# A change to a kernel

A Trainium2 kernel in Tile. Each change is traced through the code before it is run; then its result is given, and at the end why.

## The inputs

From the reference program:

~~~python
D_MODEL = 1024
BATCH = 1
SEQ = 256
DEPTH = 2
GRID_W = 64
CTX_LEN = 256
N_MIXERS = 2
N_A = (DEPTH + 1) // 2
N_B = DEPTH // 2
MLA_HEADS = 8
QK_NOPE = 128
QK_ROPE = 64
V_DIM = 128
QK_DIM = QK_NOPE + QK_ROPE
Q_LORA = 384
KV_LORA = 256
ROPE_THETA = 10000.0
Q_BLOCK = 128
GM_CHUNK = 128
GM_GROUPS = 8
GM_HALF = 2 * D_MODEL
GM_GROUP_DIM = GM_HALF // GM_GROUPS
FFN_HIDDEN = 4 * D_MODEL
N_MOD = 6
EPS = 1e-6
REL_BUCKETS = 32
REL_MAX_EXACT = 16
REL_MAX_DIST = 128
ATTN_HEADS = 8
GLA_HEADS = 4
GLA_DK = 64
GLA_DV = 128
GLA_RANK = 16
GLA_TAU = 16.0
GLA_CHUNK = 64
SWA_HEADS = ATTN_HEADS
SWA_KV_HEADS = 2
SWA_DH = 64
SWA_WINDOW = 128
MOBA_HEADS = ATTN_HEADS
MOBA_KV_HEADS = 2
MOBA_DH = 128
MOBA_BLOCK = 256
MOBA_TOPK = 3
MOBA_Q_CHUNK = 32
A_WIDTH = GLA_HEADS * GLA_DV
B_WIDTH = SWA_HEADS * SWA_DH
C_WIDTH = MOBA_HEADS * MOBA_DH
EVEN_WIDTH = A_WIDTH + B_WIDTH
EVEN_COLS = 2832
ODD_SPLITS = (C_WIDTH, MOBA_KV_HEADS * MOBA_DH, MOBA_KV_HEADS * MOBA_DH, C_WIDTH)
def setup_inputs(seed=0):
    out = dict(first_inputs(seed))
    for name, value in second_inputs(seed + 1).items():
        if name != "x":
            out[name + "_2"] = value
    return out
def setup_inputs(seed=0):
    import zlib
    import numpy as np
    out = dict(_drawn_inputs(seed))
    spreads = {}
    factors = {'ctx': 2.887,
     'norm_mix_g': 2.79,
     'mla_q_a_norm': 8.0,
     'mla_kv_a_norm': 8.0,
     'mla_q_norm': 8.0,
     'mla_k_norm': 8.0,
     'gm_ln_g': 4.91,
     'gm_ln_b': 8.0,
     'gm_bs': 4.926,
     'norm_gain_2': 3.822,
     'final_gain_2': 2.902,
     'rel_bias_2': 3.108,
     'gla_b_up_2': 3.451,
     'gla_norm_gain_2': 8.0,
     'swa_sinks_2': 8.0}
    for name, (base, spread) in spreads.items():
        noise = np.random.default_rng([zlib.crc32(name.encode()), seed]).standard_normal(out[name].shape)
        drawn = base * np.exp(spread * noise) if base else spread * noise
        out[name] = __import__('jax').numpy.asarray(drawn.astype(out[name].dtype))
    for name, factor in factors.items():
        out[name] = (out[name] * factor).astype(out[name].dtype)
    return out
~~~

## The kernel

This version passes the check below. Parts that the changes do not touch are left out, as marked.

~~~python
import math
from contextlib import ExitStack
import numpy as np
import concourse.bass as bass
import concourse.tile as tile
from concourse import mybir
from concourse._compat import with_exitstack
from concourse.masks import make_identity
F32 = mybir.dt.float32
F32R = mybir.dt.float32r
I32 = mybir.dt.int32
BF16 = mybir.dt.bfloat16
AF = mybir.ActivationFunctionType
ALU = mybir.AluOpType
AX = mybir.AxisListType
PSUM = bass.MemoryType.PSUM
DRAM = bass.MemoryType.DRAM
P = 128
D = 1024
S = 256
EPS = 1e-6
SLOT = 1024
N_RAW = 5
N_SPLIT = 6
AHEAD = 3
NB = 384
RS_MAGIC = -551520641.0
RS_A, RS_B, RS_C, RS_M = -2.668206250168118, 3.2009214969751634, -6.9879606582847655, 0.14064561923549743
class Stream:
    def __init__(self, nc, raw, hi, lo):
        self.nc, self.raw, self.hi, self.lo = nc, raw, hi, lo
        self.items = []
        self.n_dma = 0
        self.n_prep = 0
        self.parts = {}
        self.raws = {}
        self.order = []
        self.n_get = 0
        self.dma_limit = 1 << 30
        self.ahead = AHEAD
    def weight(self, ap, a, b):
        self.items.append(("w", ap, a, b))
        self.order.append(len(self.items) - 1)
    def action(self, ap, a, b, fn):
        self.items.append(("a", ap, a, b, fn))
    def raw_item(self, ap, a, b, fn):
        self.items.append(("a", ap, a, b, fn))
    def _dma(self):
        i = self.n_dma
        if i >= len(self.items):
            raise IndexError
        it = self.items[i]
        t = self.raw.tile([P, SLOT], F32, name="raw", tag="raw")
        v = t[:, :it[2] * it[3]].rearrange("p (a b) -> p a b", a=it[2])
        self.nc.sync.dma_start(out=v, in_=it[1])
        self.raws[i] = (t, v)
        self.n_dma += 1
    def _prep(self):
# ... lines 59 to 64 left out
        if it[0] == "w":
            hi = self.hi.tile([P, SLOT], F32R, name="whi", tag="whi")
            lo = self.lo.tile([P, SLOT], F32R, name="wlo", tag="wlo")
# ... lines 68 to 76 left out
    def start(self):
        while self.n_dma < min(len(self.items), self.dma_limit, N_RAW):
            self._dma()
    def upto(self, i):
        while self.n_prep <= min(i, len(self.items) - 1):
            self._prep()
    def get(self, held=0):
        w = self.n_get
        self.n_get += 1
        i = self.order[w]
        first = self.order[w - held]
        last = min(w + self.ahead, len(self.order) - 1, w - held + N_SPLIT - 1)
        self.upto(i)
        self.upto(min(self.order[last], self.dma_limit - 1))
        return self.parts.pop(i)
@with_exitstack
def fused_kernel(ctx: ExitStack, tc: tile.TileContext, a, out):
    nc = tc.nc
    pe, act, dve, pool = nc.tensor, nc.scalar, nc.vector, nc.gpsimd
    const = ctx.enter_context(tc.tile_pool(name="const", bufs=1))
    keep = ctx.enter_context(tc.tile_pool(name="keep", bufs=1))
    rawp = ctx.enter_context(tc.tile_pool(name="rawp", bufs=N_RAW))
    hip = ctx.enter_context(tc.tile_pool(name="hip", bufs=N_SPLIT))
    lop = ctx.enter_context(tc.tile_pool(name="lop", bufs=N_SPLIT))
    sm = ctx.enter_context(tc.tile_pool(name="sm", bufs=2))
    accp = ctx.enter_context(tc.tile_pool(name="accp", bufs=3, space=PSUM))
    wkp = ctx.enter_context(tc.tile_pool(name="wkp", bufs=4, space=PSUM))
    stp = ctx.enter_context(tc.tile_pool(name="stp", bufs=1, space=PSUM))
    dram = ctx.enter_context(tc.tile_pool(name="dram", bufs=1, space=DRAM))
    def acc():
        return accp.tile([P, 512], F32, name="acc", tag="acc")
    def wk():
        return wkp.tile([P, 512], F32, name="wk", tag="wk")
    def small(n, name, dt=F32):
        return sm.tile([P, n], dt, name=name, tag=name)
    def mm(o, l, r, start, stop_):
        pe.matmul(o, l, r, start=start, stop=stop_)
    def mm3(o, l, r, start, stop_):
        mm(o, l[0], r[0], start, False)
        mm(o, l[0], r[1], False, False)
        mm(o, l[1], r[0], False, stop_)
    def split(src, hi, lo):
        act.activation(out=hi, in_=src, func=AF.Copy)
        dve.tensor_tensor(out=lo, in0=src, in1=hi.bitcast(F32), op=ALU.subtract)
    def stt(o, i0, sc, i1, op0, op1, **kw):
        dve.scalar_tensor_tensor(out=o, in0=i0, scalar=sc, in1=i1, op0=op0, op1=op1, **kw)
    def tt(o, i0, i1, op):
        dve.tensor_tensor(out=o, in0=i0, in1=i1, op=op)
    def ts(o, i, s1, s2, op0, op1):
        dve.tensor_scalar(out=o, in0=i, scalar1=s1, scalar2=s2, op0=op0, op1=op1)
    def ts1(o, i, s1, op0):
        dve.tensor_scalar(out=o, in0=i, scalar1=s1, scalar2=None, op0=op0)
    def rsqrt(o, ss, n, inv, mul=1.0, pool_=None):
        pool_ = pool_ or sm
        v = pool_.tile([P, n], F32, name="rv", tag=f"rv{n > 16}")
        t = pool_.tile([P, n], F32, name="rt", tag=f"rt{n > 16}")
        y = pool_.tile([P, n], I32, name="ry", tag=f"ry{n > 16}")
# ... lines 134 to 137 left out
        def w():
            if n == 1:
                stt(t, yf, v, yf, ALU.mult, ALU.mult)
            else:
                tt(t, yf, yf, ALU.mult)
                tt(t, t, v, ALU.mult)
# ... lines 144 to 148 left out
    def rsqrt_pool(o, ss, n, inv, mul=1.0):
        def op(o_, i, s1, s2=None, op0=ALU.add, op1=None):
            if s2 is None:
                pool.tensor_scalar(out=o_, in0=i, scalar1=s1, scalar2=None, op0=op0)
            else:
                pool.tensor_scalar(out=o_, in0=i, scalar1=s1, scalar2=s2, op0=op0, op1=op1)
        def mul_(o_, i, j):
            pool.tensor_tensor(out=o_, in0=i, in1=j, op=ALU.mult)
# ... lines 157 to 172 left out
    def gained_split(o, g, hi, lo):
        act.activation(out=hi, in_=o, func=AF.Copy, scale=g)
        stt(lo, o, g, hi.bitcast(F32), ALU.mult, ALU.subtract)
    def square_sum(src, dst):
        j = sm.tile([P, D], BF16, name="junk", tag="junk", bufs=1)
        n = src.shape[-1]
        act.activation(out=j[:, :n], in_=src, func=AF.Square, accum_out=dst)
    cc = const.tile([P, 8, 32], F32, name="cc")
    pool.memset(cc, 0.0)
    craw = const.tile([P, 2, 8], F32, name="craw")
# ... lines 183 to 185 left out
    ident = const.tile([P, P], F32, name="ident")
    make_identity(nc, ident)
    ones = const.tile([P, P], F32, name="ones")
    pool.memset(ones, 1.0)
    sel = const.tile([P, 2], F32, name="sel")
    dve.tensor_reduce(out=sel, in_=ident.rearrange("p (q r) -> p r q", q=4)[:, 0:2, :], axis=AX.X, op=ALU.add)
    xT = keep.tile([P, 8, S], F32, name="xT")
    VEC = [[("ada_b", 96), ("norm_mix_g", 16)],
# ... lines 194 to 197 left out
    def columns(i, pool_, eng):
        n = sum(g[1] for g in VEC[i])
        rows = pool_.tile([n, P], F32, name=f"rows{i}")
        r = 0
        for nm, cnt in VEC[i]:
# ... lines 203 to 211 left out
        def finish():
            o = wk()
            pe.transpose(o[:, 0:n], rows, ident[0:n, 0:n])
            c = const.tile([P, n], F32, name=f"vcol{i}")
            act.activation(out=c, in_=o[:, 0:n], func=AF.Copy)
            r = 0
            for nm, cnt in VEC[i]:
                col[nm] = c[:, r:r + cnt]
                r += cnt
        return finish
    st = Stream(nc, rawp, hip, lop)
    def cols(w, k0, kn, c0, cn):
        return w[k0 * P:(k0 + kn) * P, c0:c0 + cn].rearrange("(k p) n -> p k n", p=P)
# ... lines 225 to 228 left out
    def ada_mac(i, chunk, j):
        def fn(v):
            if j == 0:
                if len(ada_pending) > 1:
                    ada_drain(1)
                t = keep.tile([P, D], F32, name="adaacc", tag="adaacc", bufs=2)
                ada_acc[i, chunk] = t
                ts1(t, v[:, 0, :], cc[:, 0, 0:1], ALU.mult)
            else:
                t = ada_acc[i, chunk]
                stt(t, v[:, 0, :], cc[:, j, 0:1], t, ALU.mult, ALU.add)
            if j == 7:
                ada_pending.append((i, chunk))
        return fn
    def ada_drain(n=99):
        while ada_pending and n > 0:
            n -= 1
            i, chunk = ada_pending.pop(0)
            t = ada_acc.pop((i, chunk))
            o = wk()
            for k in range(8):
                mm(o[:, k:k + 1], t[:, k * P:(k + 1) * P], ones[:, 0:1], True, True)
            c = const.tile([P, 8], F32, name=f"mod{i}_{chunk}")
# ... lines 252 to 255 left out
    def ada_need(i, *chunks):
        while any((i, c) not in mod for c in chunks):
            if ada_pending:
                ada_drain(1)
            else:
                st.upto(st.n_prep)
    def ada_items(lst):
        r = []
        for i, chunk in lst:
            for j in range(8):
                r.append(("a", adw[i][:, j:j + 1, chunk * D:(chunk + 1) * D], 1, D, ada_mac(i, chunk, j)))
        return r
    def add(weights, extra=()):
        e = ada_items(extra)
        n, done = len(weights), 0
        for i, w in enumerate(weights):
            while done < len(e) and done * n <= i * len(e):
                st.items.append(e[done])
                done += 1
            st.weight(*w)
        for x in e[done:]:
            st.items.append(x)
    def grid(w, rows, c0, c1, kt=4, cn=256):
        return [(cols(w, k, kt, c, cn), kt, cn) for c in range(c0, c1, cn) for k in range(0, rows // P, kt)]
    add([(cols(a["mla_wkv_a"][0], k2, 2, 0, 320), 2, 320) for k2 in range(0, 8, 2)])
    add([(cols(a["mla_wq_a"][0], k2, 2, 0, 384), 2, 384) for k2 in range(0, 8, 2)])
# ... lines 282 to 289 left out
    add(w1[:4])
    st.action(a["gm_ws"][0].rearrange("g p q -> p g q"), 8, P, lambda v: gm_weights(v))
    st.action(a["gm_bs"][0:1].rearrange("o g p -> o (g p)").to_broadcast([P, D]).unsqueeze(1), 1, D, lambda v: gm_bias(v))
    add(w1[4:], [(0, 5), (1, 0)])
    add(grid(a["ffn_w2"][0], 4096, 0, D), [(1, 1)])
# ... lines 295 to 299 left out
    bscr = dram.tile([8, 2 * NB], F32, name="bscr")
    for i, off in enumerate((NB, P, 0)):
        src = bass.AP(tensor=bscr.tensor, offset=bscr.offset + off, ap=[[1, P], [2 * NB, 8], [1, P]])
        st.action(src, 8, P, lambda v, i=i: bias_tile(i, v))
    add(w1[8:], [(1, 5)])
    add(grid(a["ffn_w2"][1], 4096, 0, D))
    we, wd = a["w_in_even_2"][0], a["w_in_odd_2"][0]
    AV, AG, AD = (512, 352), (1216, 336), (864, 352)
    def nat(w, c0, cn):
        return [(cols(w, k, 2, c0, cn), 2, cn) for k in range(0, 8, 2)]
    def pair(w, c0):
        return grid(w, D, c0, c0 + 256)
    def halves(w, order):
        return [(cols(w, 2 * k, 2, c, 512), 2, 512) for c in (0, 512) for k in order]
    EV_ORDER, OD_ORDER = (2, 0, 1, 3), (0, 1, 2, 3)
    add(nat(we, *AD) + pair(we, 2064) + pair(we, 1552) + pair(we, 2320) + pair(we, 256) + pair(we, 0) + pair(we, 1808)
        + nat(we, *AV) + nat(we, *AG) + pair(we, 2576))
    add(halves(a["w_out_even_2"][0], EV_ORDER))
    add(pair(wd, 1280) + pair(wd, 1024))
    for i in range(4):
        add(pair(wd, i * 256) + pair(wd, 1536 + i * 256))
    add(halves(a["w_out_odd_2"][0], OD_ORDER))
    gm = {}
    def gm_weights(v):
        both = late.tile([P, 24, P], F32, name="mixing", tag="tables")
        wsT, gm["bias"] = both[:, 0:8], both[:, 8:24]
        gm["wsT"] = wsT
        gm["rows"] = []
# ... lines 328 to 336 left out
    def gm_bias(v):
        b = gm["bias"]
        for c in range(16):
            g = c // 2
            stt(b[:, c], gm["rows"][g // 4][:, g % 4 * P:(g % 4 + 1) * P], col["gm_ln_b"][:, c:c + 1],
                v[:, 0, g * P:(g + 1) * P], ALU.mult, ALU.add)
    def bias_tile(i, v):
        if i == 0:
            gm["btile"] = late.tile([P, 24, P], F32, name="btile", tag="tables").rearrange("p (i h) k -> p i h k", i=3)
        for h4 in range(2):
            o = wk()
            mm(o, gm["flip"], v[:, h4 * 4:h4 * 4 + 4].rearrange("p h k -> p (h k)"), True, True)
            act.activation(out=gm["btile"][:, i, h4 * 4:h4 * 4 + 4].rearrange("p h k -> p (h k)"), in_=o, func=AF.Copy)
    def bias_rows(fp):
        rel = late.tile([33, 8], F32, name="rel")
        pool.memset(rel, -1e30)
        pool.dma_start(out=rel[0:32, :], in_=a["rel_bias_2"])
        gm["flip"] = late.tile([P, P], F32, name="flip")
        pool.dma_start(out=gm["flip"], in_=a["flip"])
        for i in range(2):
            tab = fp.tile([P, 512], F32, name="relu", tag="relu")[0:33, 0:NB]
# ... lines 358 to 360 left out
            brow = fp.tile([P, 512], F32, name="sq", tag="sq")[0:8, 0:NB]
            act.activation(out=brow, in_=o[0:8, 0:NB], func=AF.Copy)
            pool.dma_start(out=bscr[:, i * NB:(i + 1) * NB], in_=brow)
    def finish_tile(k, ps, g, nstat, by_col=False):
        xk = xT[:, k, :]
        if g is not None:
            stt(xk, ps, g[:, k:k + 1], xk, ALU.mult, ALU.add)
        else:
            tt(xk, xk, ps, ALU.add)
        sq = sm.tile([P, S], F32, name="sqx", tag="sqx")
        act.activation(out=sq, in_=xk, func=AF.Square)
        if by_col:
            for t in range(2):
                mm(nstat[:, t * 8 + k:t * 8 + k + 1], sq[:, t * P:(t + 1) * P], ones[:, 0:1], True, True)
        else:
            mm(nstat[:, 0:S], ones, sq, k == 0, k == 7)
    def new_stat():
        return stp.tile([P, 512], F32, name="stat", tag="stat")
    def out_proj(kt, rhs, finish):
        for j in range(4):
            y = [acc(), acc()]
            for b in range(kt // 4):
                w = st.get()
                for i in range(2):
                    c = slice(i * P, (i + 1) * P)
                    for k in range(4):
                        kk = b * 4 + k
                        mm3(y[i][:, 0:S], (w[0][:, k, c], w[1][:, k, c]), rhs(kk), kk == 0, kk == kt - 1)
            for i in range(2):
                finish(2 * j + i, y[i][:, 0:S])
    def out_halves(order, rhs, finish):
        for j in range(2):
            y = [acc(), acc(), acc(), wk()]
            for n, kp in enumerate(order):
                w = st.get()
                for i in range(4):
                    c = slice(i * P, (i + 1) * P)
                    for k in range(2):
                        mm3(y[i][:, 0:S], (w[0][:, k, c], w[1][:, k, c]), rhs(2 * kp + k), n == 0 and k == 0,
                            n == 3 and k == 1)
            for i in range(4):
                finish(4 * j + i, y[i][:, 0:S])
    def modulated(stat, scale, shift, hT):
        rb = sm.tile([P, S], F32, name="rstd", tag="rstd", bufs=1)
        rsqrt(rb, stat[:, 0:S], S, 1.0 / D)
        for k in range(8):
            t = sm.tile([P, S], F32, name="modt", tag="modt")
            hi, lo = hT[0][:, k, :], hT[1][:, k, :]
            stt(t, xT[:, k, :], scale[:, k:k + 1], rb, ALU.mult, ALU.mult)
            act.activation(out=hi, in_=t, func=AF.Identity, bias=shift[:, k:k + 1])
            stt(lo, t, shift[:, k:k + 1], hi.bitcast(F32), ALU.add, ALU.subtract)
    def transposed_pair(rhs, bank=wk):
        ws = [st.get(), st.get(1)]
        o = bank()
        for i in range(2):
            c = slice(i * P, (i + 1) * P)
            for k in range(8):
                w = ws[k // 4]
                mm3(o[:, i * S:(i + 1) * S], (w[0][:, k % 4, c], w[1][:, k % 4, c]), (rhs[0][:, k], rhs[1][:, k]),
                    k == 0, k == 7)
        return o
    with ExitStack() as es:
        m1 = es.enter_context(tc.tile_pool(name="m1", bufs=1))
        cqT = [m1.tile([P, 3, S], F32R, name=f"cqT{i}") for i in range(2)]
        ckT = [m1.tile([P, 2, 512], F32R, name=f"ckT{i}") for i in range(2)]
        kpe = m1.tile([P, 4, 64], F32, name="kpe")
        sspe = m1.tile([P, 4], F32, name="sspe")
        rk = m1.tile([P, 4], F32, name="rk")
        rq = m1.tile([P, 2], F32, name="rq")
        rq2 = m1.tile([P, 2], F32, name="rq2")
        ropeq = [m1.tile([P, 2, 64], F32, name=f"ropeq{i}") for i in range(2)]
        qk1 = m1.tile([P, 1], F32, name="qk1")
        def rope(dst, src, tab, t, heads, rot):
            b = lambda ap, n: ap.unsqueeze(1).to_broadcast([P, heads] + n)
            g = lambda ap: ap.rearrange("p h (g f e) -> p h g f e", g=2, f=2)
            tg = tab[1][:, t, :].rearrange("p (g f e) -> p g f e", g=2, f=2)
            for f in range(2):
                tt(g(rot)[:, :, :, f], g(src)[:, :, :, 1 - f], b(tg[:, :, f], [2, 16]), ALU.mult)
            tt(dst, src, b(tab[0][:, t, :], [64]), ALU.mult)
            tt(dst, dst, rot, ALU.add)
        with ExitStack() as e0:
            m0 = e0.enter_context(tc.tile_pool(name="m0", bufs=1))
            vec = [columns(0, m0, nc.sync), columns(1, m0, pool)]
            xc = m0.tile([P, 4, D], F32, name="xc")
            adr = {}
            def ada_dma(k):
                adr[k] = m0.tile([P, 8, 2, P], F32, name="adr", tag="adr", bufs=4)
                for chunk in range(2):
                    nc.sync.dma_start(out=adr[k][:, :, chunk], in_=adw[0][:, :, chunk * D + k * P:chunk * D + (k + 1) * P])
# ... lines 450 to 453 left out
            cosn = m0.tile([P, 2, 64], F32, name="cosn")
            sinn = m0.tile([P, 2, 64], F32, name="sinn")
            gpe = m0.tile([P, 2, 64], F32, name="gpe")
            ropek = [m0.tile([P, 2, 64], F32, name=f"ropek{i}") for i in range(2)]
# ... lines 458 to 466 left out
            kva = [acc(), acc(), acc(), stp.tile([P, 512], F32, name="stat", tag="stat")]
            mcs, hcs, cps = {}, {}, {}
            cT = m0.tile([P, 8, S], F32, name="cT")
            hx = [m0.tile([P, 8, S], F32R, name=f"hx{i}") for i in range(2)]
            rr = m0.tile([P, 4], F32, name="rr")
            ss4 = m0.tile([P, 4], F32, name="ss4")
            rb = m0.tile([P, 512], F32, name="rb")
            def col_sum(k):
                w = adr.pop(k)
                o = wk()
                for j in range(8):
                    q = slice(j % 4 * 32, j % 4 * 32 + 32)
                    mm(o[q, 0:S], cc[:, j, :], w[:, j].rearrange("p c n -> p (c n)"), j < 4, j >= 4)
                if k + 4 < 8:
                    ada_dma(k + 4)
                cps[k] = o
            def col_copy(k):
                m2 = m0.tile([P, S], F32, name="m2", tag="m2", bufs=2)
                act.activation(out=m2, in_=cps[k][:, 0:S], func=AF.Copy)
                cps[k] = m2
            def col_turn(k):
                m2 = cps[k]
                o = cps[k] = wk()
                for chunk in range(2):
                    mm(o[:, chunk * 2:chunk * 2 + 2], m2[:, chunk * P:(chunk + 1) * P], sel, True, True)
            def col_end(k):
                o = cps.pop(k)
                mc = m0.tile([P, 4], F32, name="mc", tag="mc", bufs=3)
                ts1(mc[:, 0:2], o[:, 0:2], ada_b[0][:, k:k + 1], ALU.add)
                ts(mc[:, 2:4], o[:, 2:4], ada_b[0][:, 8 + k:9 + k], 1.0, ALU.add, ALU.add)
                ts1(mc[:, 2:4], mc[:, 2:4], gmix[0][:, k:k + 1], ALU.mult)
                mcs[k] = mc
            def mod_h(k):
                mc = mcs.pop(k)
                hc = [m0.tile([P, S], F32R, name=f"hc{i}", tag=f"hc{i}", bufs=2) for i in range(2)]
                dst = ((xT, (hx[0][:, k, :], hx[1][:, k, :])), (cT, hc))
                tmp = [sm.tile([P, S], F32, name="modt", tag="modt") for _ in range(2)]
                for s_, (src, _) in enumerate(dst):
                    stt(tmp[s_], src[:, k, :], mc[:, 2 + s_:3 + s_], rb[:, s_ * S:(s_ + 1) * S], ALU.mult, ALU.mult)
                for s_, (_, (hi, lo)) in enumerate(dst):
                    act.activation(out=hi, in_=tmp[s_], func=AF.Identity, bias=mc[:, s_:s_ + 1])
                for s_, (_, (hi, lo)) in enumerate(dst):
                    stt(lo, tmp[s_], mc[:, s_:s_ + 1], hi.bitcast(F32), ALU.add, ALU.subtract)
                hcs[k] = hc
            def kv_down(k, wkv, side):
                for t4 in (2 * side, 2 * side + 1):
                    tok = slice(t4 % 2 * P, (t4 % 2 + 1) * P)
                    hk = [hcs[k][i][:, tok] if side else hx[i][:, k, tok] for i in range(2)]
                    mm3(kva[t4][:, 0:320], hk, (wkv[0][:, k % 2, :], wkv[1][:, k % 2, :]), k == 0, k == 7)
            with tc.manual_schedule(engines={mybir.EngineType.PE, mybir.EngineType.DVE, mybir.EngineType.Activation}):
# ... lines 517 to 534 left out
                for t4 in range(4):
                    diag = m0.tile([P, P], F32, name="diag", tag="diag", bufs=2)
# ... lines 537 to 577 left out
            ssk = m0.tile([P, 4], F32, name="ssk")
            ckn = xc[:, :, 0:256]
            rot = m0.tile([P, 1, 64], F32, name="rot")
# ... lines 581 to 605 left out
            ssq = m0.tile([P, 2], F32, name="ssq")
# ... lines 607 to 617 left out
        m2p = es.enter_context(tc.tile_pool(name="m2p", bufs=2))
        m3p = es.enter_context(tc.tile_pool(name="m3p", bufs=1))
        qn = [m3p.tile([P, 8, S], F32R, name=f"qn{i}") for i in range(2)]
        qp = [m3p.tile([P, 4, S], F32R, name=f"qp{i}") for i in range(2)]
        rqh = m3p.tile([P, 4, 2, 2], F32, name="rqh")
        kv = {}
        def proj_q(p):
            wa, wb = st.get(), st.get(1)
            q = m2p.tile([P, 2, 2, 192], F32, name="q", tag="q")
# ... lines 627 to 636 left out
            qr = m2p.tile([P, 2, 2, 64], F32, name="qr", tag="qr", bufs=1)
            rot = m2p.tile([P, 2, 64], F32, name="rotq", tag="rotq", bufs=1)
# ... lines 639 to 654 left out
        def proj_kv(p):
            w = st.get()
            n = m2p.tile([P, 4, 2, 2, P], F32, name="kvn", tag="kvn")
# ... lines 658 to 672 left out
            kr = m2p.tile([P, 4, 2, 64], F32, name="kr", tag="kr")
# ... lines 674 to 679 left out
        def trans_k(p):
            d = kv[p]
            for i in range(2):
                d["kn", i] = m2p.tile([P, 2, 512], F32R, name=f"kn{i}", tag=f"kn{i}")
                d["kp", i] = m2p.tile([P, 512], F32R, name=f"kp{i}", tag=f"kp{i}")
# ... lines 685 to 695 left out
        def a_scores(u):
            h, t = units[u]
            d, hh = kv[h // 2], h % 2
            o = wk()
            tok = slice(t * P, (t + 1) * P)
            r = slice(hh * 64, hh * 64 + 64)
            mm3(o, (qn[0][:, h, tok], qn[1][:, h, tok]), (d["kn", 0][:, hh], d["kn", 1][:, hh]), True, False)
            mm3(o, (qp[0][r, h // 2, tok], qp[1][r, h // 2, tok]), (d["kp", 0][r], d["kp", 1][r]), False, True)
            S_ps[u] = o
        def a_softmax(u):
# ... lines 706 to 711 left out
            e = m2p.tile([P, 512], F32, name="pr", tag="pr", bufs=3)
# ... lines 713 to 717 left out
        def a_trans(u):
            e = P_sb.pop(u)
            h, t = units[u]
            o = wk()
            for j in range(4):
                pe.transpose(o[:, j * P:(j + 1) * P], e[:, j * P:(j + 1) * P], ident)
            if t == 0:
                PT[h] = m2p.tile([P, 4, S], F32, name="pT", tag="pT")
            tok = slice(t * P, (t + 1) * P)
            act.activation(out=PT[h][:, :, tok], in_=o.rearrange("p (k q) -> p k q", k=4), func=AF.Copy)
        def a_out(h):
            d, hh = kv[h // 2], h % 2
            pt = PT.pop(h)
            o = acc()
            for j in range(4):
                mm(o[:, 0:S], d["n"][:, j, hh, 1], pt[:, j], j == 0, j == 3)
            split(o[:, 0:S], qn[0][:, h], qn[1][:, h])
# ... lines 735 to 763 left out
    late = ctx.enter_context(tc.tile_pool(name="late", bufs=1))
    def new_hT():
        return [late.tile([P, 8, S], F32R, name=f"hT{i}", tag=f"hT{i}") for i in range(2)]
    def ffn(i, stat, by_col=False):
        hT = new_hT()
        ada_need(i, 3, 4)
        modulated(stat, mod[i, 4], mod[i, 3], hT)
        with ExitStack() as es:
            fp = es.enter_context(tc.tile_pool(name=f"ffn{i}", bufs=2))
            f1 = es.enter_context(tc.tile_pool(name=f"ffnh{i}", bufs=1))
            if i == 0:
                bias_rows(fp)
            hid = [f1.tile([P, 32, S], F32R, name=f"hid{j}") for j in range(2)]
            for g in range(16):
                o = transposed_pair(hT)
                r = fp.tile([P, 512], F32, name="relu", tag="relu")
                q = fp.tile([P, 512], F32, name="sq", tag="sq")
# ... lines 781 to 791 left out
    hT = new_hT()
    ada_need(1, 0, 1)
    modulated(stat, mod[1, 1], mod[1, 0], hT)
    with ExitStack() as es:
        gp = es.enter_context(tc.tile_pool(name="gp", bufs=2))
        g1 = es.enter_context(tc.tile_pool(name="g1", bufs=1))
        v = g1.tile([P, 2, 2048], F32, name="v")
        wsT, biasT = gm["wsT"], gm["bias"]
        ug = [g1.tile([P, 16, S], F32R, name=f"ug{i}") for i in range(2)]
        stats = [g1.tile([P, 4, 6], F32, name=f"stats{t}") for t in range(2)]
# ... lines 802 to 813 left out
        for t in range(2):
            mv = small(2, "mv")
            r = small(1, "rx")
            dve.bn_aggr(out=mv, in_=stats[t])
            rsqrt(r, mv[:, 1:2], 1, 1.0)
# ... lines 819 to 822 left out
        for n in range(8):
            o = transposed_pair(hT)
            u = gp.tile([P, 2, S], F32, name="u", tag="u", bufs=3)
            act.activation(out=u.rearrange("p c t -> p (c t)"), in_=o, func=AF.Gelu)
            m = acc()
            tmp = gp.tile([P, 2, S], F32, name="mixed", tag="mixed")
# ... lines 829 to 837 left out
        ada_need(1, 2)
        stat = new_stat()
        out_proj(16, lambda k: (ug[0][:, k], ug[1][:, k]), lambda k, ps: finish_tile(k, ps, mod[1, 2], stat))
    stat = ffn(1, stat, True)
    def head_scores(q, k, own_first):
        o = wk()
        if own_first:
            mm(o[:, 0:P], q[:, P:S], k[:, P:S], True, True)
            mm(o[:, P:S], q[:, P:S], k[:, 0:P], True, True)
        else:
            mm(o[:, 0:S], q[:, P:S], k, True, True)
        mm(o[:, S:NB], q[:, 0:P], k[:, 0:P], True, True)
        return o
    def head_softmax(o, h, own_first, scale, pool_, sink=None):
        s = pool_.tile([P, NB], F32, name="hs", tag="hs", bufs=3)
        i0 = 1 if own_first else 0
        two = lambda ap: ap.rearrange("p (i k) -> p i k", i=2)
        stt(two(s[:, 0:S]), two(o[:, 0:S]), scale[:, 1:2], gm["btile"][:, i0:i0 + 2, h], ALU.mult, ALU.add)
        stt(s[:, S:NB], o[:, S:NB], scale[:, 0:1], gm["btile"][:, 1, h], ALU.mult, ALU.add)
        nm = small(2, "nm2")
        su = small(2, "su2")
        rng = (slice(S, NB), slice(0, S))
        for t in range(2):
            dve.tensor_reduce(out=nm[:, t:t + 1], in_=s[:, rng[t]], axis=AX.X, op=ALU.max, negate=True)
        if sink is not None:
            ts1(nm, nm, sink[1], ALU.min)
        for t in range(2):
            act.activation(out=s[:, rng[t]], in_=s[:, rng[t]], func=AF.Exp, bias=nm[:, t:t + 1],
                           accum_out=su[:, t:t + 1])
        if sink is not None:
            es_ = small(2, "es2")
            act.activation(out=es_, in_=nm, func=AF.Exp, bias=sink[0])
            tt(su, su, es_, ALU.add)
        dve.reciprocal(out=su, in_=su)
        for t in range(2):
            ts1(s[:, rng[t]], s[:, rng[t]], su[:, t:t + 1], ALU.mult)
        return s
    def head_trans(s, own_first, pool_):
        o = wk()
        for j, src in enumerate((2, 1, 0) if own_first else (2, 0, 1)):
            pe.transpose(o[:, j * P:(j + 1) * P], s[:, src * P:(src + 1) * P], ident)
        pt = pool_.tile([P, NB], F32, name="hpt", tag="hpt", bufs=3)
        act.activation(out=pt, in_=o[:, 0:NB], func=AF.Copy)
        return pt
    def head_out(o, v0, v1, pt):
        mm(o, v0, pt[:, 0:S], True, False)
        mm(o[:, P:S], v1, pt[:, S:NB], False, True)
    def gained(gain):
        hT = new_hT()
        for k in range(8):
            t = sm.tile([P, S], F32, name="modt", tag="modt")
            ts1(t, xT[:, k, :], gain[:, k:k + 1], ALU.mult)
            split(t, hT[0][:, k, :], hT[1][:, k, :])
        return hT
    def factors(stat, pool_, scale):
        s_ = small(2, "ssx")
        rc, rs, rh = [pool_.tile([P, 2], F32, name=n) for n in ("rc", "rs", "rh")]
        dve.tensor_reduce(out=s_, in_=stat[:, 0:16].rearrange("p (t k) -> p t k", t=2), axis=AX.X, op=ALU.add)
        rsqrt(rc, s_, 2, 1.0 / D)
        ts1(rs, rc, scale, ALU.mult)
        ts1(rh, rc, 0.5, ALU.mult)
        return rc, rs, rh
    def along(rc, pool_):
        o = wk()
        for t in range(2):
            diag = pool_.tile([P, P], F32, name=f"diag{t}")
            ts1(diag, ident, rc[:, t:t + 1], ALU.mult)
            mm(o[:, t * P:(t + 1) * P], ones, diag, True, True)
        rb = [pool_.tile([P, S], F32, name=f"rb{i}") for i in range(2)]
        for i in range(2):
            act.activation(out=rb[i], in_=o[:, 0:S], func=AF.Copy, scale=(1.0, 0.5)[i])
        return [r.unsqueeze(1).to_broadcast([P, 2, S]) for r in rb]
    def natural(hT, cn, kb, evac):
        ws_ = [st.get(i) for i in range(8 // kb)]
        ps = [acc(), acc()]
        for t in range(2):
            tok = slice(t * P, (t + 1) * P)
            for kk in range(8):
                w = ws_[kk // kb]
                mm3(ps[t][:, 0:cn], (hT[0][:, kk, tok], hT[1][:, kk, tok]), (w[0][:, kk % kb], w[1][:, kk % kb]),
                    kk == 0, kk == 7)
            evac(t, ps[t])
    def gate_pair(hT, g, rbh, pool_):
        o = transposed_pair(hT, acc)
        x = pool_.tile([P, 2, S], F32, name="halfx", tag="halfx", bufs=1)
        tt(x, o.rearrange("p (h t) -> p h t", h=2), rbh, ALU.mult)
        act.activation(out=g, in_=x, func=AF.Tanh)
        stt(g, g, 1.0, x, ALU.add, ALU.mult)
    with ExitStack() as es:
        ep = es.enter_context(tc.tile_pool(name="ep", bufs=1))
        e2 = es.enter_context(tc.tile_pool(name="e2", bufs=2))
        U = ep.tile([P, P], F32, name="U")
        V = ep.tile([P, P], F32, name="V")
        M = ep.tile([P, P], F32, name="M")
# ... lines 932 to 934 left out
        wup = ep.tile([17, 256], F32, name="wup")
        pool.dma_start(out=wup[0:16, :], in_=a["gla_w_up_2"][0])
        pool.dma_start(out=wup[16:17, :], in_=a["gla_b_up_2"])
        sink = ep.tile([P, 8], F32, name="sink")
        pool.dma_start(out=sink, in_=a["swa_sinks_2"].to_broadcast([P, 8]))
        nsink = ep.tile([P, 8], F32, name="nsink")
        ts1(nsink, sink, -1.0, ALU.mult)
        adT = ep.tile([32, S], F32, name="adT")
        pool.memset(adT, 1.0)
        attT = [ep.tile([P, 4, P], F32, name=f"attT{i}") for i in range(2)]
        for par in range(2):
            pool.memset(attT[par], 0.0)
        cT = [ep.tile([P, 8, S], F32R, name=f"cT{i}") for i in range(2)]
        rc, rs, rh = factors(stat, ep, 0.125)
        hT = gained(g2[0])
        av = ep.tile([P, 2, 512], F32, name="av")
        adn = ep.tile([P, 2, 16], F32, name="adn")
        ag = ep.tile([P, 2, 512], F32, name="ag")
        kn = ep.tile([P, 2, 256], F32, name="knat")
        kbv = ep.tile([P, 2, 256], F32, name="kbv")
        def ev(dst, lo_, src):
            def fn(t, ps):
                act.activation(out=dst[:, t, lo_:lo_ + src.stop - src.start], in_=ps[:, src], func=AF.Copy,
                               scale=rc[:, t:t + 1])
            return fn
        def ev_gate(lo_, src):
            def fn(t, ps):
                g = ag[:, t, lo_:lo_ + src.stop - src.start]
                act.activation(out=g, in_=ps[:, src], func=AF.Tanh, scale=rh[:, t:t + 1])
                stt(g, g, 1.0, ps[:, src], ALU.add, ALU.mult)
            return fn
        def ev_ad(t, ps):
            ev(adn, 0, slice(160, 176))(t, ps)
            ev(av, 352, slice(0, 160))(t, ps)
            ev_gate(0, slice(176, 352))(t, ps)
        natural(hT, 352, 2, ev_ad)
        rb2, rbh = along(rc, ep)
        o = wk()
        for t in range(2):
# ... lines 974 to 978 left out
        la = ep.tile([P, 3, 256], F32, name="la", tag="la")[:, 0:2]
        laf = la.rearrange("p t d -> p (t d)")
        kd = ep.tile([P, 2, 256], F32, name="kd")
        kdf = kd.rearrange("p t d -> p (t d)")
        z2 = kdf
        act.activation(out=z2, in_=z, func=AF.Abs)
        act.activation(out=z2, in_=z2, func=AF.Exp, scale=-1.0)
        act.activation(out=z2, in_=z2, func=AF.Ln, bias=1.0)
        stt(laf, z, 0.0, z2, ALU.min, ALU.subtract)
        natural(hT, 256, 4, ev(kbv, 0, slice(0, 256)))
        bqT = ep.tile([P, 4, S], F32, name="bqT")
        bgT = ep.tile([P, 4, S], F32, name="bgT")
        def queries(i):
            o = transposed_pair(hT, acc)
            act.activation(out=bqT[:, 2 * i:2 * i + 2].rearrange("p h t -> p (h t)"), in_=o, func=AF.Copy)
        queries(0)
        kdup = ep.tile([P, 2, 2, P], F32, name="kdup", tag="kdup")
        bkT = ep.tile([P, 2, S], F32, name="bkT")
# ... lines 997 to 1005 left out
        bv = kbv[:, :, 128:256]
        ops = {}
        def head(h):
            r = slice((h % 2) * 64, (h % 2) * 64 + 64)
            s_ = head_scores(bqT[r, h // 2, :], bkT[r, h // 4, :], False)
            s_ = head_softmax(s_, h, False, rs, e2, (sink[:, h:h + 1], nsink[:, h:h + 1]))
            pt = head_trans(s_, False, e2)
            if h % 2 == 0:
                ops[h // 2] = wk()
            o = ops[h // 2]
            g = h // 4
            head_out(o[r, 0:S], bv[:, 0, g * 64:(g + 1) * 64], bv[:, 1, g * 64:(g + 1) * 64], pt)
            if h % 2 == 1:
                tmp = sm.tile([P, S], F32, name="modt", tag="modt")
                tt(tmp, o[:, 0:S], bgT[:, h // 2, :], ALU.mult)
                split(tmp, cT[0][:, 4 + h // 2], cT[1][:, 4 + h // 2])
        gate_pair(hT, bgT[:, 0:2], rbh, e2)
        head(0)
# ... lines 1024 to 1030 left out
        eb = ep.tile([P, 2, S], F32, name="eb")
        ebr = ep.tile([P, 2, S], F32, name="ebr")
        enb = ep.tile([P, 512], F32, name="enb")
        act.activation(out=eb.rearrange("p k t -> p (k t)"), in_=bT, func=AF.Exp)
        act.activation(out=enb, in_=bT, func=AF.Exp, scale=-1.0)
        act.activation(out=kdf, in_=dif, func=AF.Exp)
        tt(ebr, eb, rb2, ALU.mult)
        natural(hT, 256, 4, ev(kn, 0, slice(0, 256)))
        head(1)
# ... lines 1040 to 1044 left out
        ke = ep.tile([P, 2, S], F32, name="ke", tag="kdup")
        tt(ke.rearrange("p k t -> p (k t)"), kT, enb, ALU.mult)
        qe = ebr
        o = transposed_pair(hT, acc)
        stt(qe.rearrange("p k t -> p (k t)"), o, 0.125, ebr.rearrange("p k t -> p (k t)"), ALU.mult, ALU.mult)
        head(2)
# ... lines 1051 to 1059 left out
        queries(1)
        head(3)
# ... lines 1062 to 1070 left out
        stt_ = ep.tile([P, 3, 256], F32, name="state", tag="la").rearrange("p n (r e) -> p n r e", r=2)
# ... lines 1072 to 1078 left out
        natural(hT, 336, 2, ev_gate(176, slice(0, 336)))
        head(4)
        oa = ep.tile([P, 2, 4, P], F32, name="oa")
        ra = ep.tile([P, 8], F32, name="ra")
        for par in range(2):
            r = slice(par * 64, par * 64 + 64)
            o = wk()
            for pr in range(2):
                h = pr * 2 + par
                for t in range(2):
                    c = slice((pr * 2 + t) * P, (pr * 2 + t + 1) * P)
                    vh = av[:, t, h * P:(h + 1) * P]
                    for n in (2 * t, 2 * t + 1):
                        cr = slice((n % 2) * 64, (n % 2) * 64 + 64)
                        mm(o[cr, c], attT[par][:, pr * 2 + t, cr], vh, True, n == 0)
                        if n > 0:
                            mm(o[cr, c], qe[r, pr, n * 64:(n + 1) * 64], stt_[r, n - 1, pr, :], False, True)
            ssa = small(4, "ssa")
            for i in range(4):
                square_sum(o[:, i * P:(i + 1) * P], ssa[:, i:i + 1])
# ... lines 1099 to 1108 left out
        gate_pair(hT, bgT[:, 2:4], rbh, e2)
        head(5)
# ... lines 1111 to 1117 left out
        head(6)
        head(7)
        stat = new_stat()
        out_halves(EV_ORDER, lambda k: (cT[0][:, k], cT[1][:, k]), lambda k, ps: finish_tile(k, ps, None, stat, True))
    with ExitStack() as es:
        op_ = es.enter_context(tc.tile_pool(name="op", bufs=1))
        o2 = es.enter_context(tc.tile_pool(name="o2", bufs=2))
        rc, rs, rh = factors(stat, op_, 128.0 ** -0.5)
        hT = gained(g2[1])
        cv = op_.tile([P, 2, 256], F32, name="cv")
        ckT2 = op_.tile([P, 2, S], F32, name="ckT2")
        cqT2 = op_.tile([P, 8, S], F32, name="cqT2")
        cgT = op_.tile([P, 8, S], F32, name="cgT")
        cT = [op_.tile([P, 8, S], F32R, name=f"dT{i}") for i in range(2)]
        def head(h):
            s_ = head_scores(cqT2[:, h, :], ckT2[:, h // 4, :], True)
            s_ = head_softmax(s_, h, True, rs, o2)
            pt = head_trans(s_, True, o2)
            o = wk()
            g = h // 4
            head_out(o[:, 0:S], cv[:, 0, g * P:(g + 1) * P], cv[:, 1, g * P:(g + 1) * P], pt)
            tmp = sm.tile([P, S], F32, name="modt", tag="modt")
            tt(tmp, o[:, 0:S], cgT[:, h, :], ALU.mult)
            split(tmp, cT[0][:, h], cT[1][:, h])
        def ev_cv(t, ps):
            act.activation(out=cv[:, t, :], in_=ps[:, 0:256], func=AF.Copy, scale=rc[:, t:t + 1])
        natural(hT, 256, 4, ev_cv)
        rb2, rbh = along(rc, op_)
        o = transposed_pair(hT, acc)
        tt(ckT2, o.rearrange("p (h t) -> p h t", h=2), rb2, ALU.mult)
        for i in range(4):
            o = transposed_pair(hT, acc)
            act.activation(out=cqT2[:, 2 * i:2 * i + 2].rearrange("p h t -> p (h t)"), in_=o, func=AF.Copy)
            if i:
                head(2 * i - 1)
            gate_pair(hT, cgT[:, 2 * i:2 * i + 2], rbh, o2)
            head(2 * i)
        head(7)
        fg = col["final_gain_2"]
        xn = {}
        stat = new_stat()
        def last(k, ps):
            xk = xT[:, k, :]
            tt(xk, xk, ps, ALU.add)
            sq = sm.tile([P, S], F32, name="sqx", tag="sqx")
            act.activation(out=sq, in_=xk, func=AF.Square)
            xg = sm.tile([P, S], F32, name="modt", tag="modt")
# ... lines 1165 to 1172 left out
        outn = op_.tile([P, 2, D], F32, name="outn")
        out_halves(OD_ORDER, lambda k: (cT[0][:, k], cT[1][:, k]), last)
        rf = factors(stat, op_, 1.0)[0]
        for n in range(2):
# ... lines 1177 to 1184 left out
def _tables():
    f = np.float32
    pos = np.arange(S)
    inv = (10000.0 ** (-np.arange(0, 32, 2, dtype=f) / f(32))).astype(f)
    ar = (pos // 64).astype(f)[:, None] * inv[None, :]
    ac = (pos % 64).astype(f)[:, None] * inv[None, :]
    ang = np.concatenate([ar, ar, ac, ac], axis=-1)
    d = 255 - np.arange(384)
# ... lines 1193 to 1196 left out
    for i in range(2):
        ok = (d >= 0) & ((d < 128) | (i == 0))
        tab[np.where(ok, bucket, 32), i * 384 + np.arange(384)] = 1.0
    s, t = np.arange(128)[:, None], np.arange(128)[None, :]
    same = s // 64 == t // 64
    tri = np.stack([(same & (s <= t)) / 16.0, (same & (s > t)) / 16.0, (same & (s <= t)) * 1.0]).astype(f)
    return {"cos": np.cos(ang).astype(f), "sin": np.sin(ang).astype(f), "buckets": tab, "tri": tri, "flip": np.ascontiguousarray(np.eye(128, dtype=f)[::-1])}
_INS = ['x', 'c', 'ctx', 'c_ctx', 'ada_w', 'ada_b', 'norm_mix_g', 'norm_ffn_g', 'mla_wq_a', 'mla_q_a_norm', 'mla_wq_b',
        'mla_wkv_a', 'mla_kv_a_norm', 'mla_wkv_b', 'mla_q_norm', 'mla_k_norm', 'mla_wo', 'gm_w_in', 'gm_ln_g',
# ... lines 1206 to 1208 left out
_OUTS = [((1, 256, 1024), 'float32')]
def kernel(**inputs):
    import concourse.bacc as _bacc
    from concourse.bass_utils import run_bass_kernel_spmd as _run
    nc = _bacc.Bacc("TRN2", target_bir_lowering=False, num_devices=1)
    arrays, args = {}, {}
    given = {name: np.ascontiguousarray(inputs[name]) for name in _INS}
    given.update(_tables())
    for name, v in given.items():
        arrays[f"in_{name}_dram"] = v
        args[name] = nc.dram_tensor(f"in_{name}_dram", v.shape, mybir.dt.from_np(v.dtype), kind="ExternalInput").ap()
    out = nc.dram_tensor("out_0_dram", _OUTS[0][0], F32, kind="ExternalOutput").ap()
# ... lines 1221 to 1225 left out
~~~

## The check

Each version is built for the chip and then run in the instruction-level simulator with its race detector on. The run must end, and the outputs must be finite and agree with the reference within bounds. A version can fail by a data race, a semaphore race, a deadlock, NaN or inf, wrong values, a read of memory that it has not written, or a refusal by the build. The simulator fills memory that was never written with NaN and refuses most reads of bytes that still belong to an earlier tile. Tile gives a tile its slot at its first write; tiles of one tag take their slots in the order in which the code first writes them, while other ready work may be reordered; a deadlock over slots is found when the kernel is built.

## Change 1, to the kernel above

~~~diff
--- before.py
+++ after.py
@@ -311,9 +311,9 @@
         return grid(w, D, c0, c0 + 256)
     def halves(w, order):
         return [(cols(w, 2 * k, 2, c, 512), 2, 512) for c in (0, 512) for k in order]
-    EV_ORDER, OD_ORDER = (2, 0, 1, 3), (0, 1, 2, 3)
+    EV_ORDER, OD_ORDER = (2, 3, 0, 1), (0, 1, 2, 3)
     add(nat(we, *AD) + pair(we, 2064) + pair(we, 1552) + pair(we, 2320) + pair(we, 256) + pair(we, 0) + pair(we, 1808)
-        + nat(we, *AV) + nat(we, *AG) + pair(we, 2576))
+        + nat(we, *AV) + pair(we, 2576) + nat(we, *AG))
     add(halves(a["w_out_even_2"][0], EV_ORDER))
     add(pair(wd, 1280) + pair(wd, 1024))
     for i in range(4):
@@ -861,12 +861,13 @@
             dve.tensor_reduce(out=nm[:, t:t + 1], in_=s[:, rng[t]], axis=AX.X, op=ALU.max, negate=True)
         if sink is not None:
             ts1(nm, nm, sink[1], ALU.min)
+        if sink is not None:
+            es_ = small(2, "es2")
+            act.activation(out=es_, in_=nm, func=AF.Exp, bias=sink[0])
         for t in range(2):
             act.activation(out=s[:, rng[t]], in_=s[:, rng[t]], func=AF.Exp, bias=nm[:, t:t + 1],
                            accum_out=su[:, t:t + 1])
         if sink is not None:
-            es_ = small(2, "es2")
-            act.activation(out=es_, in_=nm, func=AF.Exp, bias=sink[0])
             tt(su, su, es_, ALU.add)
         dve.reciprocal(out=su, in_=su)
         for t in range(2):
@@ -882,6 +883,17 @@
     def head_out(o, v0, v1, pt):
         mm(o, v0, pt[:, 0:S], True, False)
         mm(o[:, P:S], v1, pt[:, S:NB], False, True)
+    def pipeline(first, second):
+        held = {}
+        def step(h):
+            if h > 0:
+                pt = held.pop(h - 1)
+                pt = second[0](pt)
+            if h < 8:
+                held[h] = first(h)
+            if h > 0:
+                second[1](h - 1, pt)
+        return step
     def gained(gain):
         hT = new_hT()
         for k in range(8):
@@ -1005,22 +1017,24 @@
         act.activation(out=bkT.rearrange("p g t -> p (g t)"), in_=o, func=AF.Copy)
         bv = kbv[:, :, 128:256]
         ops = {}
-        def head(h):
+        def head_a(h):
             r = slice((h % 2) * 64, (h % 2) * 64 + 64)
             s_ = head_scores(bqT[r, h // 2, :], bkT[r, h // 4, :], False)
-            s_ = head_softmax(s_, h, False, rs, e2, (sink[:, h:h + 1], nsink[:, h:h + 1]))
-            pt = head_trans(s_, False, e2)
+            return head_softmax(s_, h, False, rs, e2, (sink[:, h:h + 1], nsink[:, h:h + 1]))
+        def head_b(h, pt):
             if h % 2 == 0:
-                ops[h // 2] = wk()
+                ops[h // 2] = new_stat()
             o = ops[h // 2]
+            r = slice((h % 2) * 64, (h % 2) * 64 + 64)
             g = h // 4
             head_out(o[r, 0:S], bv[:, 0, g * 64:(g + 1) * 64], bv[:, 1, g * 64:(g + 1) * 64], pt)
             if h % 2 == 1:
                 tmp = sm.tile([P, S], F32, name="modt", tag="modt")
                 tt(tmp, o[:, 0:S], bgT[:, h // 2, :], ALU.mult)
                 split(tmp, cT[0][:, 4 + h // 2], cT[1][:, 4 + h // 2])
+        step = pipeline(head_a, (lambda s_: head_trans(s_, False, e2), head_b))
+        step(0)
         gate_pair(hT, bgT[:, 0:2], rbh, e2)
-        head(0)
         bT = wk()
         for dt_ in range(2):
             for t in range(2):
@@ -1035,8 +1049,8 @@
         act.activation(out=enb, in_=bT, func=AF.Exp, scale=-1.0)
         act.activation(out=kdf, in_=dif, func=AF.Exp)
         tt(ebr, eb, rb2, ALU.mult)
+        step(1)
         natural(hT, 256, 4, ev(kn, 0, slice(0, 256)))
-        head(1)
         tt(kdf, kdf, kn.rearrange("p t d -> p (t d)"), ALU.mult)
         kT = wk()
         for dt_ in range(2):
@@ -1045,9 +1059,9 @@
         ke = ep.tile([P, 2, S], F32, name="ke", tag="kdup")
         tt(ke.rearrange("p k t -> p (k t)"), kT, enb, ALU.mult)
         qe = ebr
+        step(2)
         o = transposed_pair(hT, acc)
         stt(qe.rearrange("p k t -> p (k t)"), o, 0.125, ebr.rearrange("p k t -> p (k t)"), ALU.mult, ALU.mult)
-        head(2)
         for par in range(2):
             r = slice(par * 64, par * 64 + 64)
             o = wk()
@@ -1057,8 +1071,9 @@
                     mm(o[:, c:c + P], ke[r, pr, t * P:(t + 1) * P], qe[r, pr, t * P:(t + 1) * P], True, True)
             dve.copy_predicated(out=attT[par], mask=M.bitcast(I32).unsqueeze(1).to_broadcast([P, 4, P]),
                                 data=o.rearrange("p (i t) -> p i t", i=4))
+        step(3)
         queries(1)
-        head(3)
+        step(4)
         natural(hT, 352, 2, ev(av, 0, slice(0, 352)))
         kvps = [wk(), wk()]
         for n in range(3):
@@ -1076,8 +1091,11 @@
                 c = (pr * 2 + n // 2) * P
                 stt(stt_[:, n, pr, :], stt_[:, n - 1, pr, :], eb[:, pr, n * 64 + 63:n * 64 + 64],
                     kvps[n % 2][:, c:c + P], ALU.mult, ALU.add)
+        step(5)
+        gate_pair(hT, bgT[:, 2:4], rbh, e2)
+        step(6)
         natural(hT, 336, 2, ev_gate(176, slice(0, 336)))
-        head(4)
+        step(7)
         oa = ep.tile([P, 2, 4, P], F32, name="oa")
         ra = ep.tile([P, 8], F32, name="ra")
         for par in range(2):
@@ -1106,8 +1124,7 @@
                     h = pr * 2 + par
                     stt(oa[:, t, h, :], o[:, i * P:(i + 1) * P], rp[:, i:i + 1], ag[:, t, h * P:(h + 1) * P],
                         ALU.mult, ALU.mult)
-        gate_pair(hT, bgT[:, 2:4], rbh, e2)
-        head(5)
+        step(8)
         glag = col["gla_norm_gain_2"]
         for t in range(2):
             o = wk()
@@ -1115,8 +1132,6 @@
                 pe.transpose(o[:, h * P:(h + 1) * P], oa[:, t, h, :], ident)
             tok = slice(t * P, (t + 1) * P)
             gained_split(o.rearrange("p (k q) -> p k q", k=4), glag, cT[0][:, 0:4, tok], cT[1][:, 0:4, tok])
-        head(6)
-        head(7)
         stat = new_stat()
         out_halves(EV_ORDER, lambda k: (cT[0][:, k], cT[1][:, k]), lambda k, ps: finish_tile(k, ps, None, stat, True))
     with ExitStack() as es:
@@ -1129,16 +1144,17 @@
         cqT2 = op_.tile([P, 8, S], F32, name="cqT2")
         cgT = op_.tile([P, 8, S], F32, name="cgT")
         cT = [op_.tile([P, 8, S], F32R, name=f"dT{i}") for i in range(2)]
-        def head(h):
+        def head_a(h):
             s_ = head_scores(cqT2[:, h, :], ckT2[:, h // 4, :], True)
-            s_ = head_softmax(s_, h, True, rs, o2)
-            pt = head_trans(s_, True, o2)
+            return head_softmax(s_, h, True, rs, o2)
+        def head_b(h, pt):
             o = wk()
             g = h // 4
             head_out(o[:, 0:S], cv[:, 0, g * P:(g + 1) * P], cv[:, 1, g * P:(g + 1) * P], pt)
             tmp = sm.tile([P, S], F32, name="modt", tag="modt")
             tt(tmp, o[:, 0:S], cgT[:, h, :], ALU.mult)
             split(tmp, cT[0][:, h], cT[1][:, h])
+        step = pipeline(head_a, (lambda s_: head_trans(s_, True, o2), head_b))
         def ev_cv(t, ps):
             act.activation(out=cv[:, t, :], in_=ps[:, 0:256], func=AF.Copy, scale=rc[:, t:t + 1])
         natural(hT, 256, 4, ev_cv)
@@ -1148,11 +1164,10 @@
         for i in range(4):
             o = transposed_pair(hT, acc)
             act.activation(out=cqT2[:, 2 * i:2 * i + 2].rearrange("p h t -> p (h t)"), in_=o, func=AF.Copy)
-            if i:
-                head(2 * i - 1)
+            step(2 * i)
             gate_pair(hT, cgT[:, 2 * i:2 * i + 2], rbh, o2)
-            head(2 * i)
-        head(7)
+            step(2 * i + 1)
+        step(8)
         fg = col["final_gain_2"]
         xn = {}
         stat = new_stat()
~~~

### Trace

1. Hunks in order.
 - `EV_ORDER` becomes `(2, 3, 0, 1)`, and the stream takes `pair(we, 2576)` before `nat(we, *AG)`. Tags raw, whi, wlo.
 - `head_softmax`: the `es2` tile and its Exp move ahead of the two row Exps.
 - New `pipeline(first, second)`, pure Python over `held`.
 - Even block: `head` is split into `head_a` and `head_b`. `ops[h // 2]` moves from `wk()` to `new_stat()` (stp, one bank). `step(0)` to `step(8)` replace `head(0..7)`, and the second `gate_pair` moves ahead of the AG `natural`.
 - Odd block: the same split with `o = wk()`, and `step(2*i)`, `step(2*i+1)`, `step(8)`.

2. Weight order. The new list is AD, 2064, 1552, 2320, 256, 0, 1808, AV, 2576, AG. The gets in the new code run as follows: `natural(hT, 352, 2, ev_ad)` takes 4; `natural(... kbv ...)` 2; `queries(0)` 2; `gate_pair(... 0:2 ...)` 2; `natural(... kn ...)` 2; the `qe` `transposed_pair` 2; `queries(1)` 2; `natural(... av ...)` 4; `gate_pair(... 2:4 ...)` 2; `natural(hT, 336, 2, ...)` 4. Each consumer meets its own columns. The steps take no weights, so their placement cannot shift the list.

3. Can a get now need more than six split slots? With `held`, `last` is at most `w - held + N_SPLIT - 1`. For AG after the pair: first get held=0, w: prepared up to w+3. Fourth get, held=3: up to (w+3)-3+5 = w+5, which is six tiles from w. Tile w+5 reuses the slot of w-1, the last weight of pair 2576, whose matmuls stand earlier in code. For the pair after AV, get w+1 with held=1 prepares up to w+4, reusing w-2, also already consumed. Items here are all weights, at most 4*256 = 1024 elements, equal to `SLOT`. The bound closes it.

4. `EV_ORDER`. `halves(w, order)` loads pair k in the sequence 2,3,0,1, and `out_halves(EV_ORDER, ...)` uses `rhs(2 * kp + k)`, so the contraction runs over 4,5,6,7,0,1,2,3. Start is at n == 0, k == 0 and stop at n == 3, k == 1. All eight are covered once; only fp32 summation order changes.

5. Softmax order. `es_` reads `nm` after `ts1(nm, nm, sink[1], ALU.min)`, and nothing writes `nm` afterwards. The row Exps write `s` and `su`; `tt(su, su, es_, ALU.add)` follows all of them. With `sink` None both blocks are skipped. The scalar bias operands are [P, 1] columns: `sink[0]` and `nm[:, t:t+1]`. Tile orders the cross-engine reads.

6. `pipeline` by hand. step(0): no pop, `held[0] = first(0)`. step(4): pop 3, transpose it, `first(4)`, then `head_b(3, pt)`. step(8): pop 7, transpose, `h < 8` false, `head_b(7, pt)`. Each head is transposed once and finished once; `pt` is set whenever it is used.
 Slots: `hs` has bufs=3, and s_{h-1} and s_h overlap at most by code order, so two are live. `hpt` is used within its step. `nm2`, `su2`, `es2` die inside `head_softmax`.

7. Even block, are inputs of each `first(h)` written? `queries(0)` fills `bqT[:, 0:2]`, heads 0 to 3; step(0) to step(3) follow it and follow the `bkT` copy. step(4) reads `bqT[r, 2, :]`, and `queries(1)` stands directly before it. Head 7 reads index 3, written there too.

8. And `bgT`? `head_b(1)` in step(2) reads `bgT[:, 0]`, `head_b(3)` in step(4) reads `bgT[:, 1]`: both after the first `gate_pair`. `head_b(5)` runs in step(6) and reads `bgT[:, 2]`; the second `gate_pair` is between step(5) and step(6). step(5) finishes head 4, which is even and reads no gate. `head_b(7)` in step(8) reads index 3. The placement between steps 5 and 6 is exactly what index 2 needs.

9. The single stat bank. Its earlier holder is the `stat` from `ffn(1, stat, True)`, last read by the `tensor_reduce` in `factors`, before step(0). `ops[0]` is first written in step(1), finished in step(2) by `tt(tmp, o[:, 0:S], ...)`; `ops[1]` starts in step(3), `ops[2]` in step(5), `ops[3]` in step(7) with its reader in step(8). Then `stat = new_stat()` for `out_halves`. Does anything between two paired steps ask for stat? `natural`, `gate_pair` and `queries` use acc, the gated-attention pieces use wk. No tile is asked for while its predecessor still lacks an earlier reader, so no slot cycle.

10. Accumulation bits in that bank. An even head writes partitions 0-63: start over columns 0:256, then add into 128:256. The odd head starts on partitions 64-127. The Trainium skill's page "PSUM — Partial Sum Buffer" says a first matmul clears bits over the bank times the written 32-partition quadrants. Quadrants 2 and 3 are disjoint from 0 and 1, and the even head's group is already finished. DVE reads only after both.

11. wk pressure (4 banks). Within a step: transpose target, evacuated by `act.activation(out=pt, ...)`, and scores, evacuated by the two `stt`. Around step(1), `bT` and `dif` have been consumed by Exps. At step(2), `kT` was read by `tt(ke..., kT, enb, ...)`. At step(5), `kvps` had its last `stt`. At step(7) none is held. Moving `ops` off wk lowers the demand. Bank total stays 3 + 4 + 1 = 8.

12. Moved reads of the gated attention. `ag[:, :, 176:512]` is written by `natural(hT, 336, 2, ...)`, before step(7) and before the `par` loop reading it. `cT[0:4]` is written by `gained_split` after step(8); indices 4 to 7 by `head_b`. All come before `out_halves`.

13. Odd block. Iteration 0: step(0) reads `cqT2[:, 0]`, just copied; `gate_pair` fills `cgT[:, 0:2]`; step(1) finishes head 0 with `cgT[:, 0]`. Iteration 2: step(4) finishes head 3 with `cgT[:, 3]` from iteration 1 and scores head 4 from `cqT2[:, 4]`; step(5) finishes head 4 after its gate. The final step(8) finishes 7 before `out_halves`. Closures: `cT`, `rs` and `step` are rebound only after the even block's step(8).

14. Left-out parts (`rsqrt`, `last`, `_prep`, and lines around the state) are not judged. No new SBUF tile appears, and the new operands are DVE reads and TensorE writes of one more PSUM bank, both legal. The riskiest new access is `head_b`'s use of the one stat bank across two steps; `tt(tmp, o[:, 0:S], bgT[:, h // 2, :], ALU.mult)` in each odd head releases it before the next `new_stat()` is written. The forecast is that the version should pass.

Verdict before the run: it passes the check (chance of passing: 91 in 100).

### Result

The version passed the check.

## Why change 1 passed

A near version read memory that it had not written, or went out of bounds:

~~~text
RuntimeError: Attempt to read data for sbuf tensor bgT_8780 (id: 1284) accessed memory that's potentially conflicting with
  - hid1_6379 (line 776, id: 979)
~~~

From that version to this one:

~~~diff
--- before.py
+++ after.py
@@ -312,7 +312,7 @@
     def halves(w, order):
         return [(cols(w, 2 * k, 2, c, 512), 2, 512) for c in (0, 512) for k in order]
-    EV_ORDER, OD_ORDER = (2, 0, 1, 3), (0, 1, 2, 3)
+    EV_ORDER, OD_ORDER = (2, 3, 0, 1), (0, 1, 2, 3)
     add(nat(we, *AD) + pair(we, 2064) + pair(we, 1552) + pair(we, 2320) + pair(we, 256) + pair(we, 0) + pair(we, 1808)
-        + nat(we, *AV) + nat(we, *AG) + pair(we, 2576))
+        + nat(we, *AV) + pair(we, 2576) + nat(we, *AG))
     add(halves(a["w_out_even_2"][0], EV_ORDER))
     add(pair(wd, 1280) + pair(wd, 1024))
@@ -1093,6 +1093,8 @@
                     kvps[n % 2][:, c:c + P], ALU.mult, ALU.add)
         step(5)
+        gate_pair(hT, bgT[:, 2:4], rbh, e2)
+        step(6)
         natural(hT, 336, 2, ev_gate(176, slice(0, 336)))
-        step(6)
+        step(7)
         oa = ep.tile([P, 2, 4, P], F32, name="oa")
         ra = ep.tile([P, 8], F32, name="ra")
@@ -1123,6 +1125,5 @@
                     stt(oa[:, t, h, :], o[:, i * P:(i + 1) * P], rp[:, i:i + 1], ag[:, t, h * P:(h + 1) * P],
                         ALU.mult, ALU.mult)
-        gate_pair(hT, bgT[:, 2:4], rbh, e2)
-        step(7)
+        step(8)
         glag = col["gla_norm_gain_2"]
         for t in range(2):
@@ -1132,5 +1133,4 @@
             tok = slice(t * P, (t + 1) * P)
             gained_split(o.rearrange("p (k q) -> p k q", k=4), glag, cT[0][:, 0:4, tok], cT[1][:, 0:4, tok])
-        step(8)
         stat = new_stat()
         out_halves(EV_ORDER, lambda k: (cT[0][:, k], cT[1][:, k]), lambda k, ps: finish_tile(k, ps, None, stat, True))
~~~

The change could most easily have broken at the gate tile. `step(h)` also finishes head h-1, and odd heads read the gate: `tt(tmp, o[:, 0:S], bgT[:, h // 2, :], ALU.mult)`. So `step(6)` finishes head 5 and reads `bgT[:, 2]`, whose only writer is `gate_pair(hT, bgT[:, 2:4], rbh, e2)`. In this version that call stands directly before `step(6)`. `step(5)` may precede it, since it finishes head 4, which is even and reads no gate.

The near version called `step(6)` after the AG `natural`, with the `gate_pair` only after the `par` loop. Head 5 therefore multiplied by columns that nothing had written. The message names `bgT_8780` as the tensor read and `hid1_6379` as the conflicting owner: the bytes still carried the earlier feed-forward tile. It does not print the slice, but index 2 is the likely one. The rule comes from the check: a version can fail by a read of memory that it has not written, and the simulator refuses most reads of bytes that still belong to an earlier tile.

Moving the call also changes which weights it takes from the ordered stream. The list was changed to `pair(we, 2576) + nat(we, *AG)`, so the gate pair and the 336-column projection each still get their own columns. The new `EV_ORDER` feeds both loading and contraction and plays no part in the message.

On a chip. No chip run of this version is shown, and a pass in the simulator leaves that open.

The trace in hindsight. The forecast was right. Step 8 decided it: head 5 is finished in `step(6)`, after the second `gate_pair`, and `step(5)`, which finishes head 4, reads no gate. Step 2 supports it by matching the weight list to the moved call. Step 6 is false in "so two are live": `head_trans` of head h-1 stands before `first(h)`, so in code order one `hs` tile is live at a time, of three slots. Step 14 named the stat bank as the riskiest access; the near version's fault was the `bgT` read. That version already used `new_stat()` for `ops`, so its message does not bear on the bank; the pass settles the slots of step 9 at the build, and step 10 for the simulator only. Steps 3 and 11 lean partly on left-out lines: `_prep`, and where `dif` is made.

To carry over. When a loop body is split so that call h also finishes item h-1, list for each call which index the delayed half reads and check that its writer stands before that call; if the writer takes weights from an ordered stream, check that the list moved with it.
